# A change to a kernel

A Trainium2 kernel in raw Bass. Each change is traced through the code before it is run; then its result is given, and at the end why.

## The inputs

From the reference program:

~~~python
D_MODEL = 1024
BATCH = 1
SEQ = 2048
DEPTH = 1
CHUNK = 64
HEAD_DIM = 64
ROPE_THETA = 10000.0
EPS = 1e-6
MASK_VALUE = -1e30
BRANCH_W = D_MODEL // 2
N_BRANCH = 3
SWA_HEADS = BRANCH_W // HEAD_DIM
SWA_KV_HEADS = 2
SWA_WINDOW = 128
SWA_WIN_CHUNKS = SWA_WINDOW // CHUNK
DSA_HEADS = BRANCH_W // HEAD_DIM
IDX_HEADS = 4
IDX_DIM = 64
DSA_TOPK_MAX = 256
DSA_QBLOCK = 128
MEM_LEN = 256
MEM_HEADS = 4
MEM_HEAD_DIM = BRANCH_W // MEM_HEADS
A_Q = SWA_HEADS * HEAD_DIM
A_KV = SWA_KV_HEADS * HEAD_DIM
B_Q = DSA_HEADS * HEAD_DIM
B_KV = HEAD_DIM
B_QI = IDX_HEADS * IDX_DIM
B_KI = IDX_DIM
B_WI = IDX_HEADS
C_Q = MEM_HEADS * MEM_HEAD_DIM
GATE_COLS = N_BRANCH * D_MODEL
SPLIT_SIZES = (A_Q, A_KV, A_KV, BRANCH_W,
               B_Q, B_KV, B_KV, B_QI, B_KI, B_WI, BRANCH_W,
               C_Q, BRANCH_W,
               GATE_COLS)
IN_COLS = sum(SPLIT_SIZES)
kernel_name = "hybrid_swa_sink_dsa_memxattn_gated"
_drawn_inputs = setup_inputs
def setup_inputs(seed: int = 0) -> dict:
    key = jax.random.key(seed)
    ks = jax.random.split(key, 12)
    x = jax.random.normal(ks[0], (BATCH, SEQ, D_MODEL), jnp.float32)
    mem = jax.random.normal(ks[1], (BATCH, MEM_LEN, D_MODEL), jnp.float32)
    offsets = jax.random.randint(ks[2], (BATCH, 1), 0, 16, dtype=jnp.int32) * CHUNK
    positions = (jnp.arange(SEQ, dtype=jnp.int32)[None, :] + offsets).astype(jnp.int32)
    g_in = 1.0 + 0.02 * jax.random.normal(ks[3], (DEPTH, D_MODEL), jnp.float32)
    w_in = jax.random.normal(ks[4], (DEPTH, D_MODEL, IN_COLS), jnp.float32) * D_MODEL ** -0.5
    attn_sinks = 0.5 * jax.random.normal(ks[5], (DEPTH, SWA_HEADS), jnp.float32)
    g_mem = 1.0 + 0.02 * jax.random.normal(ks[6], (DEPTH, D_MODEL), jnp.float32)
    w_mem_kv = jax.random.normal(ks[7], (DEPTH, D_MODEL, 2 * BRANCH_W), jnp.float32) * D_MODEL ** -0.5
    w_branch = jax.random.normal(ks[8], (DEPTH, N_BRANCH, BRANCH_W, D_MODEL), jnp.float32) * BRANCH_W ** -0.5
    w_out = jax.random.normal(ks[9], (DEPTH, D_MODEL, D_MODEL), jnp.float32) * D_MODEL ** -0.5
    g_final = 1.0 + 0.02 * jax.random.normal(ks[10], (D_MODEL,), jnp.float32)
    return {'x': x, 'mem': mem, 'positions': positions, 'g_in': g_in, 'w_in': w_in,
            'attn_sinks': attn_sinks, 'g_mem': g_mem, 'w_mem_kv': w_mem_kv,
            'w_branch': w_branch, 'w_out': w_out, 'g_final': g_final}
def setup_inputs(seed=0):
    import zlib
    import numpy as np
    out = dict(_drawn_inputs(seed))
    spreads = {}
    factors = {'g_in': 8.0, 'attn_sinks': 8.0, 'g_mem': 8.0, 'g_final': 2.922}
    for name, (base, spread) in spreads.items():
        noise = np.random.default_rng([zlib.crc32(name.encode()), seed]).standard_normal(out[name].shape)
        drawn = base * np.exp(spread * noise) if base else spread * noise
        out[name] = __import__('jax').numpy.asarray(drawn.astype(out[name].dtype))
    for name, factor in factors.items():
        out[name] = (out[name] * factor).astype(out[name].dtype)
    return out
~~~

## The kernel

This version passes the check below. Parts that the changes do not touch are left out, as marked.

~~~python
from contextlib import ExitStack
import numpy as np
import concourse.bass as bass
from concourse import mybir
F32, F32R, I32 = mybir.dt.float32, mybir.dt.float32r, mybir.dt.int32
ALU = mybir.AluOpType
ACT = mybir.ActivationFunctionType
AX = mybir.AxisListType
P = 128
D, SEQ, MEM = 1024, 2048, 256
KC = D // P
BW = D // 2
BC = BW // P
T = 512
NG = SEQ // T
NT = T // P
CHUNK, HD = 64, 64
# ... lines 18 to 20 left out
MASKED = -1e30
LOWEST = -3.4028234663852886e38
A_Q, A_K, A_V, A_Z = 0, 512, 640, 768
# ... lines 24 to 26 left out
    def __init__(self, kind, role=None, source=None, src=None, which=None, branch=None, g=None, i=None,
                 h=None, m=None, tt=None, of=None, n=None, col=None, kc=None, width=None, moving=None, n_tok=None,
                 first=None, keys=None, chunks=None, groups=None, items=None, parts=None, unit=None,
                 wt=None, u=None, evac=None, used=None, f=None, x=None, y=None, k=None, a=None, tr=None,
                 p=None, before=None, turn_r=None):
        self.kind = kind
        self.role, self.source, self.src, self.which, self.branch, self.g = role, source, src, which, branch, g
        self.i, self.h, self.m, self.tt, self.of, self.col = i, h, m, tt, of, col
        self.kc, self.width, self.moving, self.n_tok, self.first, self.keys = kc, width, moving, n_tok, first, keys
        self.chunks, self.groups, self.items, self.parts, self.unit, self.wt = chunks, groups, items, parts, unit, wt
        self.u, self.evac, self.used, self.f, self.x, self.y = u, evac, used, f, x, y
        self.k, self.a, self.tr, self.p, self.before, self.turn_r, self.n = k, a, tr, p, before, turn_r, n
def order_of_work():
# ... lines 40 to 50 left out
    def unit(role, src, col, kc=KC, width=P, moving="h", n_tok=T, **more):
        st = Step("unit", role=role, src=src, col=col, kc=kc, width=width, moving=moving,
                  n_tok=n_tok, wt=take("wt"), u=take("u"), **more)
        freed(pj_freed, "act", "pj")
        st.evac = pj_freed[-1][1]
        if role in ("kv", "qi", "kiw", "q", "ak", "av", "mv"):
            st.f = take("f")
        if role in ("z", "mk", "cq", "gate"):
# ... lines 59 to 66 left out
    def turned(specs):
        units = []
        for k in range(len(specs) + 2):
            if k < len(specs):
                role, src, col, more = specs[k]
                units.append(unit(role, src, col, **more))
            if k >= 2:
                st = units[k - 2]
                banks = {"kv": 2, "qi": 4, "kiw": 1, "q": 2, "ak": 4}.get(st.role, 0)
                if banks:
                    steps.append(Step("restack", unit=st, tr=take("tr", banks), k=st.k, before=n["stacked"]))
                    n["stacked"] = n["tr"]
            if 1 <= k <= len(specs):
                st = units[k - 1]
                if st.role not in ("av", "mv"):
                    st.k = take("k")
                steps.append(Step("turn", unit=st, tr=take("tr")))
                st.turn_r = steps[-1].tr
# ... lines 85 to 90 left out
    def attention(branch, g):
        if branch == "b":
            items, keys = [(tt, h) for tt in range(NT) for h in range(8)], T * (g + 1)
            chunks = [(c, min(1024, keys - c)) for c in range(0, keys, 1024)]
        else:
# ... lines 96 to 103 stand in the diff
            for c, size in chunks:
                it.chunks.append((c, size, take("s")))
                if branch == "b":
# ... lines 107 to 112 left out
        group.x = n["x"]
# ... lines 114 to 136 left out
    for g in range(NG):
# ... lines 138 to 145 left out
        st = Step("index", g=g, keys=T * (g + 1), parts=[], tr=n["tr"])
        for tt in range(NT):
# ... lines 148 to 160 left out
        attention("c", g)
        branch(2, g)
        for i in range(4):
            unit("z", "w_in", A_Z + i * P, i=i, g=g, y=n["y"])
            if i % 2:
                select_bits(g, 1)
        turned([("ak", "w_in", A_K, dict(g=g)), ("av", "w_in", A_V, dict(g=g))]
               + [("q", "w_in", A_Q + i * P, dict(g=g, i=i, of="a")) for i in range(4)])
        attention("a", g)
        branch(0, g)
        for i in range(4):
            unit("z", "w_in", B_Z + i * P, i=i, g=g, y=n["y"])
        select_bits(g, 10)
        steps.append(Step("select", g=g, keys=T * (g + 1)))
        turned([("q", "w_in", B_Q + i * P, dict(g=g, i=i, of="b")) for i in range(4)])
# ... lines 176 to 182 left out
def hybrid_block(nc, x, mem, positions, g_in, w_in, attn_sinks, g_mem, w_mem_kv, w_branch, w_out,
# ... lines 184 to 194 left out
    with ctx:
        at = [(nc.sbuf_base + 63) // 64 * 64]
        def sb(name, shape, dt=F32, offset=None):
            size = int(np.prod(shape[1:])) * (1 if dt == mybir.dt.uint8 else 4)
            if offset is None:
                offset, at[0] = at[0], at[0] + (size + 31) // 32 * 32
            return nc.alloc_sbuf_tensor_at(name, shape, dt, offset=offset)
        def region(size):
            at[0] += size
            return at[0] - size
        def sem(name):
            return ctx.enter_context(nc.semaphore(name))
# ... lines 207 to 215 stand in the diff
        rows = sb("rows", [P, NT, D], offset=score_at + 2 * SEQ * 4)
        merged_at = region(16384)
# ... lines 218 to 232 stand in the diff
        t2 = sb("t2", [P, T], offset=p_at + 6144)
        stack = sb("stack", [P, 2, 1024], F32R, offset=p_at + 8192)
        rel = sb("rel", [P, 2, 1024], offset=p_at + 8192)
        pt_at = region(8192)
        ptH = sb("ptH", [P, 2, T], F32R, offset=pt_at)
# ... lines 238 to 245 stand in the diff
        wi = sb("wi", [P, NT, 4])
        inv = sb("inv", [P, 32])
        posi, posf = sb("posi", [P, SEQ // P], I32), sb("posf", [P, SEQ // P])
# ... lines 249 to 252 left out
        rden, top, den = (sb(n, [P, 2, NT]) for n in ("rden", "top", "den"))
        snk, esnk, nmx, psum = (sb(n, [P, 2, NT]) for n in ("snk", "esnk", "nmx", "psum"))
        bits = sb("bits", [P, 5, NT], I32)
        ubits, cand, flip, thr, gi = (bits[:, i, :] for i in range(5))
        assert at[0] <= nc.sbuf_usable_end, at[0]
# ... lines 258 to 263 stand in the diff
            return ap.unsqueeze(2).broadcast_to([P, n, 2, HD])
        def tabled(table, n):
            return table[:, :, :].unsqueeze(2).broadcast_to([P, NT, n, 32])
        mKH = memkv[:, 0:1024].rearrange("p (h m) -> p h m", h=4)
        mKL = memkv[:, 1024:2048].rearrange("p (h m) -> p h m", h=4)
        mVH = memkv[:, 2048:3072].rearrange("p (t n) -> p t n", t=2)
        mVL = memkv[:, 3072:4096].rearrange("p (t n) -> p t n", t=2)
        PJ = [ctx.enter_context(nc.psum_tensor(f"PJ{i}", [P, T], F32)) for i in range(2)]
        TR = [ctx.enter_context(nc.psum_tensor(f"TR{i}", [P, T], F32)) for i in range(2)]
        SC = [ctx.enter_context(nc.psum_tensor(f"SC{i}", [P, 1024], F32)) for i in range(2)]
# ... lines 274 to 278 left out
        S = {n: sem(n) for n in names}
# ... lines 280 to 293 left out
        def _(sp):
# ... lines 295 to 308 left out
            for st in steps:
# ... lines 310 to 322 left out
                elif st.kind == "split_m":
                    sp.wait_ge(S["y_lo"], st.y)
                    sp.dma_start(rows[:, :, :], x_v[st.g]).then_inc(S["rows_in"], 16)
                    sp.dma_start(gfin[:, :], g_final.unsqueeze(0).broadcast_to([P, D])).then_inc(S["gfin_in"], 16)
                elif st.kind == "finish":
                    sp.wait_ge(S["out_ready"], st.g + 1)
                    sp.dma_start(out_v[st.g], rows[:, :, :]).then_inc(S["store"], 16)
# ... lines 330 to 334 left out
        def _(pe):
            def transposes(tr, blocks, parts=False):
                if tr >= 2:
                    pe.wait_ge(S["tr_free"], tr - 1)
                for at_col, src in blocks:
                    k, m = src.shape[0], src.shape[1]
                    bank = TR[tr % 2][0:m, at_col:at_col + k]
# ... lines 342 to 351 stand in the diff
                        lhs = qst[:, it.h, it.tt * P:(it.tt + 1) * P]
                        for o in range(0, size, 512):
                            nc.tensor.matmul(bank[:, o:o + 512], lhs, kA[:, c + o:c + o + 512], start=True, stop=False)
                            last = nc.tensor.matmul(bank[:, o:o + 512], lhs, kB[:, c + o:c + o + 512], start=False, stop=True)
                    for tt in range(NT):
                        o = tt * 256
                        tok = slice(tt * P, (tt + 1) * P)
                        if branch == "a":
                            lhs, kv = qst[:, it.h, tok], it.h // 4
                            keys = slice(tt * P, tt * P + 256)
                            nc.tensor.matmul(bank[:, o:o + 256], identR[:, :], wmask[:, 0 if g == 0 and tt == 0 else 1, :],
                                             start=True, stop=False)
                            nc.tensor.matmul(bank[:, o:o + 256], lhs, wkA[:, kv, keys], start=False, stop=False)
                            last = nc.tensor.matmul(bank[:, o:o + 256], lhs, wkB[:, kv, keys], start=False, stop=True)
                        elif branch == "c":
                            qh, ql = qst[:, it.h, tok], qst[:, 4 + it.h, tok]
                            nc.tensor.matmul(bank[:, o:o + 256], qh, mKH[:, it.h, :], start=True, stop=False)
# ... lines 369 to 412 stand in the diff
                if st.kind == "norm":
                    nt = 2 if st.source == "mem" else NT
                    pe.wait_ge(S["scaled"], norms.index(st) + 1)
# ... lines 416 to 418 left out
                elif st.kind == "unit":
                    pe.wait_ge(S["lo_ready"], st.wt + 1)
                    if st.moving == "y":
                        pe.wait_ge(S["y_lo"], st.y)
# ... lines 423 to 449 left out
                elif st.kind == "index":
                    pe.wait_ge(S["tr_free"], st.tr)
                    for tt, h, c, size, s, _ in st.parts:
                        wait_bank(pe, s_freed, s, "s")
                        for o in range(0, size, 512):
                            for i in range(2):
                                last = nc.tensor.matmul(SC[s % 2][:, o:o + 512], qst[:, 4 * i + h, tt * P:(tt + 1) * P],
                                                        kiS[:, c + o:c + o + 512], start=(i == 0), stop=(i == 1))
                        last.then_inc(S["s_full"], 1)
                elif st.kind == "attention":
                    if st.branch == "c":
                        pe.wait_ge(S["mixed"], st.x)
                        if st.g:
# ... lines 463 to 477 stand in the diff
                        tt, half = divmod(j, 2)
                        transposes(st.tr + j, [(m * P, ob[:, 4 * half + m, tt * P:(tt + 1) * P]) for m in range(4)])
        @block.scalar
        def _(act):
            def split_hi(wt):
# ... lines 483 to 486 left out
                nc.scalar.activation(tile_of(wH, un), tile_of(raw, un), ACT.Copy).then_inc(S["hi_ready"], 1)
            n_squares = [0]
            def squares(tiles, src, junk):
                for t in range(tiles):
# ... lines 491 to 493 left out
                    nc.scalar.activation(junk[:, :], src[:, t, :], ACT.Square,
                                         accum_out=ssq[:, t:t + 1]).then_inc(S["squared"], 1)
            def root(n, tiles):
                act.wait_ge(S["var_ready"], n)
                nc.scalar.activation(rstd[:, 0:tiles], var[:, 0:tiles], ACT.Sqrt).then_inc(S["rooted"], 1)
# ... lines 499 to 508 stand in the diff
                    bank = SC[it.chunks[0][2] % 2]
                    for tt in range(NT):
                        cols = slice(tt * 256, tt * 256 + 256)
# ... lines 512 to 524 stand in the diff
            split_hi(1)
            for st in steps:
# ... lines 527 to 539 left out
                elif st.kind == "norm":
                    nt = 2 if st.source == "mem" else NT
                    for k in range(KC):
                        act.wait_ge(S["tr_full"], st.tr + k + 1)
                        nc.scalar.activation(hH[:, k, 0:nt * P], TR[(st.tr + k) % 2][:, 0:nt * P], ACT.Copy,
                                             scale=gcol[:, 0 if st.source == "mem" else 1, k:k + 1]).then_inc(S["h_hi"], 1)
                elif st.kind == "unit":
# ... lines 547 to 568 left out
                    elif st.role == "gate":
                        nc.scalar.activation(sg[:, st.x % 2, :], bank, ACT.Sigmoid).then_inc(S["act_pj"], 1)
                    elif st.role == "up":
                        nc.scalar.activation(ub[:, (st.x + 1) % 2, :], PJ[(st.u + 1) % 2][:, :], ACT.Copy).then_inc(S["act_pj"], 1)
                    elif st.role == "out":
                        nc.scalar.activation(ob[:, st.m, :], bank, ACT.Copy).then_inc(S["act_pj"], 1)
                elif st.kind == "turn":
                    turn_r.append(st.tr)
                elif st.kind == "restack":
                    un = st.unit
                    act.wait_ge(S["roped"], st.k + 1)
                    if st.k:
                        act.wait_ge(S["tr_full"], st.before)
# ... lines 582 to 584 left out
                    else:
                        last = nc.scalar.activation(stack_view(0, nh), twice(t1_heads(nh), NT * nh), ACT.Copy)
                    last.then_inc(S["stack_hi"], 1)
                elif st.kind == "index":
                    for tt, h, c, size, s, n in st.parts:
                        act.wait_ge(S["s_full"], s + 1)
                        if n >= 2:
                            act.wait_ge(S["rel_used"], n - 1)
# ... lines 593 to 605 stand in the diff
                elif st.kind == "split_m":
                    act.wait_ge(S["mixed"], st.x)
                    for half in range(2):
                        nc.scalar.activation(hH[:, 4 * half:4 * half + 4, :], merged[:, 4 * half:4 * half + 4, :],
                                             ACT.Copy).then_inc(S["m_hi"], 1)
# ... lines 611 to 616 left out
        def _(pool):
            done = [0]
            def link(ins):
                done[0] += 1
                ins.then_inc(S["pool_step"], 1)
                pool.wait_ge(S["pool_step"], done[0])
            def split_lo(wt):
# ... lines 624 to 633 stand in the diff
            link(nc.gpsimd.memset(wmask[0:64, :, 192:256].bitcast(F32), MASKED))
            link(nc.gpsimd.memset(wmask[64:128, :, 0:128].bitcast(F32), MASKED))
# ... lines 636 to 645 stand in the diff
                if st.kind == "unit":
                    if st.wt + 2 < len(units):
# ... lines 648 to 651 left out
                    if st.role == "mk":
                        nc.gpsimd.tensor_tensor(mKL[:, st.h, :], b, mKH[:, st.h, :].bitcast(F32), ALU.subtract).then_inc(S["mixed"], 1)
                    elif st.role == "cq":
                        nc.gpsimd.tensor_tensor(qst[:, 4 + st.i, :], b, qst[:, st.i, :].bitcast(F32), ALU.subtract).then_inc(S["mixed"], 1)
                    elif st.role == "z":
# ... lines 657 to 660 left out
                        nc.gpsimd.tensor_tensor(zs[:, st.i, :], a, b, ALU.mult).then_inc(S["mixed"], 1)
                    elif st.role == "up":
                        for half in range(2):
# ... lines 664 to 666 left out
                            if st.first:
                                nc.gpsimd.tensor_tensor(sum_m, a, b, ALU.mult).then_inc(S["mixed"], 1)
# ... lines 669 to 671 left out
                elif st.kind == "restack":
# ... lines 673 to 675 left out
                    hi = stack_view(0, nh).bitcast(F32)
                    if un.role in ("q", "kiw"):
                        last = nc.gpsimd.tensor_tensor(stack_view(0, nh)[:, :, 1, :], t1_heads(nh), hi[:, :, 0, :], ALU.subtract)
                    else:
                        last = nc.gpsimd.tensor_tensor(stack_view(1, nh), twice(t1_heads(nh), NT * nh), hi, ALU.subtract)
                    last.then_inc(S["stack_lo"], 1)
# ... lines 682 to 688 stand in the diff
                    pool.wait_ge(S["y_hi"], st.y + 1)
                    nc.gpsimd.tensor_tensor(ysL[:, :, :], zs[:, :, :], ysH[:, :, :].bitcast(F32), ALU.subtract).then_inc(S["y_lo"], 1)
                elif st.kind == "split_m":
                    for half in range(2):
                        pool.wait_ge(S["m_hi"], 2 * st.g + half + 1)
                        ms = slice(4 * half, 4 * half + 4)
                        last = nc.gpsimd.tensor_tensor(hL[:, ms, :], merged[:, ms, :], hH[:, ms, :].bitcast(F32), ALU.subtract)
                    last.then_inc(S["m_lo"], 1)
        @block.vector
        def _(dve):
            done = [0]
            def link(ins):
                done[0] += 1
                ins.then_inc(S["dve_step"], 1)
                dve.wait_ge(S["dve_step"], done[0])
            TT, TS, STT = nc.vector.tensor_tensor, nc.vector.tensor_scalar, nc.vector.scalar_tensor_tensor
# ... lines 705 to 720 left out
            def tables(g):
# ... lines 722 to 729 left out
                for i in range(2):
# ... lines 731 to 739 left out
                    TS(folded, folded, 3.1415925, -3.1415925, ALU.min, ALU.max).then_inc(S["ang_ready"], 1)
            def rope(un, tr, k):
                bank = TR[tr % 2]
                dve.wait_ge(S["tr_full"], tr + 1)
                cols = bank[:, 0:NT * P].rearrange("p (t c) -> p t c", t=NT)
                nh = 1 if un.role in ("kv", "kiw") else 2
                if k:
# ... lines 747 to 755 stand in the diff
                src4 = cols[:, :, 0:nh * HD].rearrange("p t (n c) -> p t n c", c=32)
                t1v = t1[:, 0:NT * nh * HD].rearrange("p (t n c) -> p t n c", t=NT, c=32)
                t2v = t2[:, 0:NT * nh * HD].rearrange("p (t n c) -> p t n c", t=NT, c=32)
                TT(t1v, src4, tabled(cos, n), ALU.mult)
# ... lines 760 to 766 left out
                TT(a[:, :, 1, :], a[:, :, 1, :], b[:, :, 1, :], ALU.add).then_inc(S["roped"], 1)
            def put(tr, dst):
                dve.wait_ge(S["tr_full"], tr + 1)
                nc.vector.tensor_copy(dst, TR[tr % 2][:, :]).then_inc(S["tr_free"], 1)
            def window_values(un, tr):
                dve.wait_ge(S["tr_full"], tr + 1)
                if un.role == "av":
                    dst = wv[:, HD + 2 * P:HD + 10 * P].rearrange("p (n c) -> p n c", c=P)
                    src = TR[tr % 2][:, :].rearrange("p (n c) -> p n c", c=HD)
                    hi, lo = dst[:, :, 0:HD], dst[:, :, HD:P]
                else:
                    src = TR[tr % 2][:, 0:MEM].rearrange("p (n c) -> p n c", c=P)
                    hi, lo = (m[:, :, un.h * P:(un.h + 1) * P] for m in (mVH, mVL))
                link(nc.vector.tensor_copy(hi, src))
                TT(lo, src, hi.bitcast(F32), ALU.subtract).then_inc(S["tr_free"], 1)
            def masked(it, i):
# ... lines 783 to 789 stand in the diff
                    dve.wait_ge(S["dve_s"], s_freed[s][1])
                    highest = top[:, a, 0:1]
                    if i:
                        link(TT(highest, highest, top[:, a, 1:2], ALU.max))
                    TS(nmx[:, a, 0:1], highest, -HD ** -0.5, None, ALU.mult).then_inc(S["p_sub"], 1)
            def maxima(it, branch):
                a, s = it.a % 2, it.chunks[0][2]
                dve.wait_ge(S["s_full"], s + 1)
                sc = SC[s % 2][:, :].rearrange("p (t c) -> p t c", t=NT)
                link(nc.vector.tensor_reduce(top[:, a, :], sc, AX.X, ALU.max))
                if branch == "a":
                    link(TS(top[:, a, :], top[:, a, :], HD ** -0.5, sink[:, it.h:it.h + 1], ALU.mult, ALU.max))
                    link(TS(nmx[:, a, :], top[:, a, :], -1.0, None, ALU.mult))
# ... lines 803 to 816 stand in the diff
                    sums = den[:, a, :]
                nc.vector.reciprocal(rden[:, a, :], sums).then_inc(S["rden_ready"], 1)
            def turned_lo(it, j):
                tr, p = it.tr + j, it.p + j
                dve.wait_ge(S["pt_hi"], p + 1)
                TT(ptL[:, p % 2, :], TR[tr % 2][:, :], ptH[:, p % 2, :].bitcast(F32), ALU.subtract).then_inc(S["tr_free"], 1)
            def gated(it, branch):
                dve.wait_ge(S["pv_done"], it.p + it.groups)
                if branch == "c":
                    rows, tile, tok = slice(0, P), it.h, slice(0, T)
                else:
# ... lines 828 to 833 stand in the diff
                link(STT(thr, flip, -2 ** 31, bits_in, ALU.bitwise_or, ALU.bitwise_xor))
            def counts(keys, compare):
                for b in range(NT):
                    link(TS(above[:, 0:keys], score[:, b, 0:keys], thr.bitcast(F32)[:, b:b + 1], 0.0, compare, ALU.add,
                            accum_out=cnt[:, b:b + 1]))
# ... lines 839 to 869 left out
            dve.wait_ge(S["consts"], 1)
            link(nc.vector.tensor_copy(posf[:, :], posi[:, :]))
            for st in steps:
                if st.kind == "prepare":
# ... lines 874 to 877 left out
                    last.then_inc(S["scaled"], 1)
                    if st.source == "x":
                        tables(st.g)
                elif st.kind == "norm":
                    n, nt = norms.index(st), 2 if st.source == "mem" else NT
                    for k in range(KC):
                        dve.wait_ge(S["h_hi"], n * KC + k + 1)
                        STT(hL[:, k, 0:nt * P], TR[(st.tr + k) % 2][:, 0:nt * P],
                            gcol[:, 0 if st.source == "mem" else 1, k:k + 1], hH[:, k, 0:nt * P].bitcast(F32),
                            ALU.mult, ALU.subtract).then_inc(S["tr_free"], 1)
                elif st.kind == "turn":
# ... lines 889 to 898 stand in the diff
                        rope(un, st.tr, un.k)
                elif st.kind == "restack":
                    un = st.unit
                    tok = slice(un.g * T, (un.g + 1) * T)
# ... lines 903 to 914 left out
                elif st.kind == "index":
                    for tt, h, c, size, s, m in st.parts:
# ... lines 917 to 926 left out
                        if h == 3 and c + size == st.keys:
                            link(bar(st.g, tt, st.keys, LOWEST))
                elif st.kind == "bit":
                    threshold_bit(st.keys, st.i)
                elif st.kind == "select":
# ... lines 932 to 963 stand in the diff
                        tt, half = divmod(j, 2)
                        dve.wait_ge(S["tr_full"], st.tr + j + 1)
                        row = rows[:, tt, half * T:(half + 1) * T]
                        TT(row, TR[(st.tr + j) % 2][:, :], row, ALU.add).then_inc(S["tr_free"], 1)
                    inverse_rms(NT)
                    dve.wait_ge(S["gfin_in"], 16 * (st.g + 1))
                    for t in range(NT):
                        last = STT(rows[:, t, :], rows[:, t, :], rstd[:, t:t + 1], gfin[:, :], ALU.mult, ALU.mult)
                    last.then_inc(S["out_ready"], 1)
# ... lines 973 to 989 left out
~~~

## The check

Each version is built for the chip and then run in the instruction-level simulator with its race detector on. The run must end, and the outputs must be finite and agree with the reference within bounds. A version can fail by a data race, a semaphore race, a deadlock, NaN or inf, wrong values, a read of memory that it has not written, or a refusal by the build. The simulator fills memory that was never written with NaN and refuses most reads of bytes that still belong to an earlier tile.

## Change 1, to the kernel above

~~~diff
--- before.py
+++ after.py
@@ -96,8 +96,11 @@
             items, keys = [(None, h) for h in range(4 if branch == "c" else 8)], 256
             chunks = [(0, NT * 256)]
         group = Step("attention", branch=branch, g=g, keys=keys, items=[])
+        group.n = min(4, 3 * SEQ // keys) if branch == "b" else 2
         for tt, h in items:
             it = Step("item", tt=tt, h=h, a=take("a"), u=take("u"), chunks=[])
+            it.i = len(group.items) % group.n
+            it.keys = keys
             freed(pj_freed, "dve", "pj")
             it.used = pj_freed[-1][1]
             it.n = take("b_items" if branch == "b" else "ac_items")
@@ -207,9 +210,8 @@
         hH, hL = sb("hH", [P, KC, T], F32R), sb("hL", [P, KC, T], F32R)
         raw, wH, wL = (sb(n, [P, 2, KC, P], d) for n, d in (("raw", F32), ("wH", F32R), ("wL", F32R)))
         kA, kB, kiS = (sb(n, [P, SEQ], F32R) for n in ("kA", "kB", "kiS"))
-        vS = sb("vS", [P, HD + SEQ // P * P], F32R)
-        wkA, wkB = sb("wkA", [P, 2, P + T], F32R), sb("wkB", [P, 2, P + T], F32R)
-        wv = sb("wv", [P, HD + (NT + 1) * 2 * P], F32R)
+        vS = sb("vS", [P, SEQ // P, 3, HD], F32R)
+        ckA, ckB, cv = (sb(n, [P, 2, P], F32R) for n in ("ckA", "ckB", "cv"))
         score_at = region(NT * SEQ * 4)
         score = sb("score", [P, NT, SEQ], offset=score_at)
         squared_rows = sb("squared_rows", [P, D], offset=score_at + SEQ * 4)
@@ -218,15 +220,18 @@
         merged = sb("merged", [P, KC, T], offset=merged_at)
         ob = sb("ob", [P, KC, T], offset=merged_at)
         memkv = sb("memkv", [P, 4096], F32R, offset=merged_at)
-        ysH, ysL = sb("ysH", [P, BC, T], F32R), sb("ysL", [P, BC, T], F32R)
+        ys_at = region(16384)
+        ysH, ysL = sb("ysH", [P, BC, T], F32R, ys_at), sb("ysL", [P, BC, T], F32R, ys_at + 8192)
+        wkA, wkB = (sb(n, [P, 2, P + T], F32R, ys_at + o) for n, o in (("wkA", 0), ("wkB", 5120)))
+        wv = sb("wv", [P, HD + (NT + 1) * 2 * P], F32R, ys_at + 10240)
         zs_at = region(8192)
         zs = sb("zs", [P, BC, T], offset=zs_at)
         gfin = sb("gfin", [P, D], offset=zs_at)
         qst_at = region(16384)
         qst = sb("qst", [P, 8, T], F32R, offset=qst_at)
         junk = sb("junk", [P, D], offset=qst_at)
-        p_at = region(16384)
-        prob = sb("prob", [P, 2, SEQ], offset=p_at)
+        p_at = region(3 * SEQ * 4)
+        prob = sb("prob", [P, 3, SEQ], offset=p_at)
         xs = sb("xs", [P, NT, D], offset=p_at)
         fT = sb("fT", [P, 2, T], offset=p_at)
         t1 = sb("t1", [P, T], offset=p_at + 4096)
@@ -238,8 +243,10 @@
         ptL = sb("ptL", [P, 2, T], F32R, offset=pt_at + 4096)
         sg = sb("sg", [P, 2, T], offset=pt_at)
         ub = sb("ub", [P, 2, T], offset=pt_at + 4096)
-        ident = sb("ident", [P, P])
-        above = sb("above", [P, SEQ], mybir.dt.uint8)
+        above_at = region(SEQ)
+        above = sb("above", [P, SEQ], mybir.dt.uint8, offset=above_at)
+        made = sb("made", [P, P], offset=above_at)
+        rsum = sb("rsum", [P, 2 * P], offset=above_at + 512)
         cos, sin = sb("cos", [P, NT, 32]), sb("sin", [P, NT, 32])
         wmask = sb("wmask", [P, 2, 256], F32R)
         identR = sb("identR", [P, P], F32R)
@@ -258,6 +265,9 @@
         ang, turns, folded = (score[:, 0, i * 128:(i + 1) * 128].rearrange("p (t j) -> p t j", t=NT) for i in range(3))
         def t1_heads(nh):
             return t1[:, 0:NT * nh * HD].rearrange("p (n c) -> p n c", c=HD)
+        def held(it, branch, of=None):
+            size = it.keys if branch == "b" else SEQ
+            return prob[:, :, :].rearrange("p a c -> p (a c)")[:, it.i * size:it.i * size + (it.keys if branch == "b" else 1024)]
         def stack_view(which, nh):
             return stack[:, which, 0:NT * nh * P].rearrange("p (n a c) -> p n a c", a=2, c=HD)
         def twice(ap, n):
@@ -342,10 +352,10 @@
                     if parts:
                         last = nc.tensor.transpose(bank.bitcast(F32R), src, identR[0:k, 0:k])
                     else:
-                        last = nc.tensor.transpose(bank, src, ident[0:k, 0:k])
+                        last = nc.tensor.transpose(bank, src, identR[0:k, 0:k].bitcast(F32))
                 last.then_inc(S["tr_full"], 1)
-            def scores(it, branch, g):
-                for c, size, s in it.chunks:
+            def scores(it, branch, g, chunks=(0, 1)):
+                for c, size, s in [it.chunks[i] for i in chunks if i < len(it.chunks)]:
                     wait_bank(pe, s_freed, s, "s")
                     bank = SC[s % 2]
                     if branch == "b":
@@ -369,44 +379,43 @@
                             nc.tensor.matmul(bank[:, o:o + 256], qh, mKL[:, it.h, :], start=False, stop=False)
                             last = nc.tensor.matmul(bank[:, o:o + 256], ql, mKH[:, it.h, :], start=False, stop=True)
                     last.then_inc(S["s_full"], 1)
-            def values(it, branch):
-                slot = prob[:, it.a % 2, :]
-                pe.wait_ge(S["p_ready" if branch == "b" else "p_ready_ac"], it.n + 1)
-                for j in range(it.groups + 1):
-                    if j < it.groups:
-                        if branch == "b":
-                            cols = [(4 * j + i) * P for i in range(4)]
-                        else:
-                            cols = [tt * 256 + j * P for tt in range(NT)]
-                        transposes(it.tr + j, [(i * P, slot[:, c:c + P]) for i, c in enumerate(cols)])
-                    if j >= 1:
-                        products(it, branch, j - 1)
+            def turned(it, branch, j):
+                slot = held(it, branch)
+                if j == 0:
+                    if branch == "b":
+                        pe.wait_ge(S["p_exp"], it.a + 1)
+                    else:
+                        pe.wait_ge(S["p_ready_ac"], it.n + 1)
+                if branch == "b":
+                    cols = [(4 * j + i) * P for i in range(4)]
+                else:
+                    cols = [tt * 256 + j * P for tt in range(NT)]
+                transposes(it.tr + j, [(i * P, slot[:, c:c + P]) for i, c in enumerate(cols)])
             def products(it, branch, j):
                 if j == 0:
                     wait_bank(pe, pj_freed, it.u, "pj")
                 pe.wait_ge(S["tr_free"], it.tr + j + 1)
                 H, L = ptH[:, (it.p + j) % 2, :], ptL[:, (it.p + j) % 2, :]
                 bank, odd = PJ[it.u % 2], it.h % 2
-                rows = P if odd or branch == "c" else HD
                 end = j == it.groups - 1
-                if branch == "c":
-                    vh, vl = mVH[:, j, it.h * P:(it.h + 1) * P], mVL[:, j, it.h * P:(it.h + 1) * P]
-                    for i, (v, p) in enumerate(((vh, H), (vl, H), (vh, L))):
-                        last = nc.tensor.matmul(bank[:, :], v, p, start=(j == 0 and i == 0), stop=(end and i == 2))
-                else:
-                    for b in range(4):
-                        if branch == "b":
-                            src, base, col = vS, (4 * j + b) * P, 0
-                        else:
-                            src, base, col = wv, ((b + j) * 2 + it.h // 4) * P, b * P
-                        vh = src[:, base:base + P] if odd else src[:, HD + base:2 * HD + base]
-                        vl = src[:, HD + base:HD + base + P] if odd else src[:, 2 * HD + base:3 * HD + base]
-                        p = slice(b * P, (b + 1) * P)
-                        for i, (v, pr) in enumerate(((vh, H), (vl, H), (vh, L))):
-                            last = nc.tensor.matmul(bank[0:rows, col:col + P], v, pr[:, p],
-                                                    start=(j == 0 and b == 0 and i == 0),
-                                                    stop=(end and i == 2 and (branch == "a" or b == 3)),
-                                                    skip_group_check=True)
+                for b in range(1 if branch == "c" else 4):
+                    p = slice(b * P, (b + 1) * P)
+                    if branch == "c":
+                        vh, vl = mVH[:, j, it.h * P:(it.h + 1) * P], mVL[:, j, it.h * P:(it.h + 1) * P]
+                        col, p = slice(0, T), slice(0, T)
+                    elif branch == "b":
+                        v = vS[:, 4 * j + b, :, :].rearrange("p a c -> p (a c)")
+                        vh, vl = v[:, 0:P], v[:, P:P + HD]
+                        col = slice(0, P)
+                    else:
+                        base, col = ((b + j) * 2 + it.h // 4) * P, p
+                        vh = wv[:, base:base + P] if odd else wv[:, HD + base:2 * HD + base]
+                        vl = wv[:, HD + base:HD + base + P] if odd else wv[:, 2 * HD + base:3 * HD + base]
+                    last_block = end and (branch != "b" or b == 3)
+                    for i, (v, pr) in enumerate(((vh, H), (vl, H), (vh, L))):
+                        m = HD if (branch == "a" and not odd) or (branch == "b" and i == 1) else P
+                        last = nc.tensor.matmul(bank[0:m, col], v, pr[:, p], start=(j == 0 and b == 0 and i == 0),
+                                                stop=(last_block and i == 2), skip_group_check=True)
                 last.then_inc(S["pv_done"], 1)
             pe.wait_ge(S["consts"], 1)
             for st in steps:
@@ -463,15 +472,20 @@
                             pe.wait_ge(S["mem_in"], 16 * st.g)
                     else:
                         pe.wait_ge(S["tr_free"], st.items[0].tr)
-                    n_items = len(st.items)
-                    scores(st.items[0], st.branch, st.g)
-                    scores(st.items[1], st.branch, st.g)
-                    for i, it in enumerate(st.items):
-                        if st.branch != "b" and i + 2 < n_items:
-                            scores(st.items[i + 2], st.branch, st.g)
-                        values(it, st.branch)
-                        if st.branch == "b" and i + 2 < n_items:
-                            scores(st.items[i + 2], st.branch, st.g)
+                    items, branch = st.items, st.branch
+                    scores(items[0], branch, st.g)
+                    scores(items[1], branch, st.g)
+                    behind = None
+                    for i, it in enumerate(items):
+                        for j in range(it.groups):
+                            turned(it, branch, j)
+                            if behind:
+                                products(behind[0], branch, behind[1])
+                            behind = (it, j)
+                            if i + 2 < len(items):
+                                scores(items[i + 2], branch, st.g, [c for c in range(2) if min(2 * c, it.groups - 1) == j])
+                    if behind:
+                        products(behind[0], branch, behind[1])
                 elif st.kind == "finish":
                     pe.wait_ge(S["act_pj"], st.evac)
                     for j in range(2 * NT):
@@ -499,10 +513,10 @@
             def exps(it, branch, keys):
                 act.wait_ge(S["p_sub"], it.a + 1)
                 scale = (P if branch == "c" else HD) ** -0.5
-                slot = prob[:, it.a % 2, :]
+                slot = held(it, branch)
                 if branch == "b":
-                    nc.scalar.activation(slot[:, 0:keys], slot[:, 0:keys], ACT.Exp, bias=nmx[:, it.a % 2, 0:1],
-                                         scale=scale, accum_out=psum[:, it.a % 2, 0:1]).then_inc(S["p_exp"], 1)
+                    nc.scalar.activation(slot, slot, ACT.Exp, bias=nmx[:, it.a % 2, 0:1],
+                                         scale=scale).then_inc(S["p_exp"], 1)
                 else:
                     if branch == "a":
                         nc.scalar.activation(esnk[:, it.a % 2, :], snk[:, it.a % 2, :], ACT.Exp)
@@ -512,13 +526,12 @@
                         last = nc.scalar.activation(slot[:, cols], bank[:, cols], ACT.Exp, bias=nmx[:, it.a % 2, tt:tt + 1],
                                                     scale=scale, accum_out=psum[:, it.a % 2, tt:tt + 1])
                     last.then_inc(S["p_exp"], 1)
-            def turned_hi(it):
-                for j in range(it.groups):
-                    tr, p = it.tr + j, it.p + j
-                    act.wait_ge(S["tr_full"], tr + 1)
-                    if p >= 2:
-                        act.wait_ge(S["pv_done"], p - 1)
-                    nc.scalar.activation(ptH[:, p % 2, :], TR[tr % 2][:, :], ACT.Copy).then_inc(S["pt_hi"], 1)
+            def turned_hi(it, j):
+                tr, p = it.tr + j, it.p + j
+                act.wait_ge(S["tr_full"], tr + 1)
+                if p >= 2:
+                    act.wait_ge(S["pv_done"], p - 1)
+                nc.scalar.activation(ptH[:, p % 2, :], TR[tr % 2][:, :], ACT.Copy).then_inc(S["pt_hi"], 1)
             turn_r = []
             n_prepared = n_root = 0
             split_hi(0)
@@ -593,13 +606,15 @@
                         nc.scalar.activation(rel[:, n % 2, 0:size], SC[s % 2][:, 0:size], ACT.Relu).then_inc(S["act_s"], 1)
                 elif st.kind == "attention":
                     act.wait_ge(S["mixed"], st.x)
-                    ahead = 1 if st.branch == "b" else 2
-                    for it in st.items[:ahead]:
+                    items, b = st.items, st.branch == "b"
+                    ahead = 1 if b else 2
+                    for it in items[:ahead]:
                         exps(it, st.branch, st.keys)
-                    for i, it in enumerate(st.items):
-                        turned_hi(it)
-                        if i + ahead < len(st.items):
-                            exps(st.items[i + ahead], st.branch, st.keys)
+                    for i, it in enumerate(items):
+                        for j in range(it.groups):
+                            turned_hi(it, j)
+                            if j == min(1, it.groups - 1) and i + ahead < len(items):
+                                exps(items[i + ahead], st.branch, st.keys)
                 elif st.kind == "split_y":
                     act.wait_ge(S["dve_pj"], st.used)
                     nc.scalar.activation(ysH[:, :, :], zs[:, :, :], ACT.Copy).then_inc(S["y_hi"], 1)
@@ -624,10 +639,10 @@
                 un = units[wt]
                 pool.wait_ge(S["hi_ready"], wt + 1)
                 nc.gpsimd.tensor_tensor(tile_of(wL, un), tile_of(raw, un), tile_of(wH, un).bitcast(F32), ALU.subtract).then_inc(S["lo_ready"], 1)
-            link(nc.gpsimd.memset(ident[:, :], 0.0))
-            link(nc.gpsimd.affine_select(out=ident[:, :], in_=ident[:, :], compare_op=ALU.not_equal, fill=1.0,
+            link(nc.gpsimd.memset(made[:, :], 0.0))
+            link(nc.gpsimd.affine_select(out=made[:, :], in_=made[:, :], compare_op=ALU.not_equal, fill=1.0,
                                          base=0, pattern=[[-1, P]], channel_multiplier=1))
-            link(nc.gpsimd.tensor_copy(identR[:, :], ident[:, :]))
+            link(nc.gpsimd.tensor_copy(identR[:, :], made[:, :]))
             link(nc.gpsimd.memset(wmask[:, :, :].bitcast(F32), 0.0))
             link(nc.gpsimd.memset(wmask[0:64, 0, 0:128].bitcast(F32), MASKED))
             link(nc.gpsimd.memset(wmask[0:64, 1, 0:64].bitcast(F32), MASKED))
@@ -636,10 +651,10 @@
             freq = np.power(np.float32(THETA), -np.arange(32, dtype=np.float32) * 2 / HD).astype(np.float32)
             for j in range(32):
                 link(nc.gpsimd.memset(inv[:, j:j + 1], float(freq[j])))
-            link(nc.gpsimd.memset(vS[:, 0:HD].bitcast(F32), 0.0))
-            link(nc.gpsimd.memset(wv[:, 0:HD + 2 * P].bitcast(F32), 0.0))
-            link(nc.gpsimd.memset(wkA[:, :, 0:P].bitcast(F32), 0.0))
-            nc.gpsimd.memset(wkB[:, :, 0:P].bitcast(F32), 0.0).then_inc(S["consts"], 1)
+            link(nc.gpsimd.memset(vS[:, :, 1, :].bitcast(F32), 1.0))
+            for carried in (ckA, ckB, cv):
+                last = nc.gpsimd.memset(carried[:, :, :].bitcast(F32), 0.0)
+            last.then_inc(S["consts"], 1)
             split_lo(0)
             split_lo(1)
             for st in steps:
@@ -682,7 +697,7 @@
                 elif st.kind == "attention" and st.branch != "b":
                     for it in st.items:
                         pool.wait_ge(S["rden_ready"], it.n + 1)
-                        pr = prob[:, it.a % 2, 0:1024].rearrange("p (t c) -> p t c", t=NT)
+                        pr = held(it, st.branch).rearrange("p (t c) -> p t c", t=NT)
                         nc.gpsimd.tensor_tensor(pr, pr, rden[:, it.a % 2, :].unsqueeze(2).broadcast_to([P, NT, 256]),
                                                 ALU.mult).then_inc(S["p_ready_ac"], 1)
                 elif st.kind == "split_y":
@@ -747,9 +762,9 @@
                     dve.wait_ge(S["stack_hi"], k)
                     dve.wait_ge(S["stack_lo"], k)
                 if un.role == "kv":
-                    dst = vS[:, HD + un.g * T:HD + (un.g + 1) * T].rearrange("p (t c) -> p t c", t=NT)
-                    link(nc.vector.tensor_copy(dst[:, :, 0:HD], cols[:, :, HD:P]))
-                    TT(dst[:, :, HD:P], cols[:, :, HD:P], dst[:, :, 0:HD].bitcast(F32), ALU.subtract)
+                    hi, lo = (vS[:, un.g * NT:(un.g + 1) * NT, part, :] for part in (0, 2))
+                    link(nc.vector.tensor_copy(hi, cols[:, :, HD:P]))
+                    TT(lo, cols[:, :, HD:P], hi.bitcast(F32), ALU.subtract)
                 elif un.role == "kiw":
                     TS(wi[:, :, :], cols[:, :, HD:HD + 4], 2.0 ** -4, None, ALU.mult)
                 n = 2 * nh
@@ -783,7 +798,7 @@
                 a = it.a % 2
                 c, size, s = it.chunks[i]
                 dve.wait_ge(S["s_full"], s + 1)
-                nc.vector.tensor_tensor_reduce(prob[:, a, c:c + size], SC[s % 2][:, 0:size],
+                nc.vector.tensor_tensor_reduce(held(it, "b")[:, c:c + size], SC[s % 2][:, 0:size],
                                                score[:, it.tt, c:c + size], 1.0, LOWEST, ALU.add,
                                                ALU.max, top[:, a, i:i + 1]).then_inc(S["dve_s"], 1)
                 if i + 1 == len(it.chunks):
@@ -803,14 +818,9 @@
                     TS(snk[:, a, :], nmx[:, a, :], sink[:, it.h:it.h + 1], None, ALU.add).then_inc(S["p_sub"], 1)
                 else:
                     TS(nmx[:, a, :], top[:, a, :], -P ** -0.5, None, ALU.mult).then_inc(S["p_sub"], 1)
-            def reciprocals(it, branch, keys):
+            def reciprocals(it, branch):
                 a = it.a % 2
                 dve.wait_ge(S["p_exp"], it.a + 1)
-                if branch == "b":
-                    link(nc.vector.reciprocal(rden[:, a, 0:1], psum[:, a, 0:1]))
-                    slot = prob[:, a, 0:keys]
-                    TS(slot, slot, rden[:, a, 0:1], None, ALU.mult).then_inc(S["p_ready"], 1)
-                    return
                 sums = psum[:, a, :]
                 if branch == "a":
                     link(TT(den[:, a, :], sums, esnk[:, a, :], ALU.add))
@@ -828,6 +838,12 @@
                     rows, tile = slice(HD * (it.h % 2), HD * (it.h % 2) + HD), it.h // 2
                     tok = slice(0, T) if it.tt is None else slice(it.tt * P, (it.tt + 1) * P)
                 z = zs[rows, tile, tok]
+                if branch == "b":
+                    bank = PJ[it.u % 2]
+                    link(nc.vector.reciprocal(rsum[0:HD, 0:P], bank[HD:P, 0:P]))
+                    link(TT(rsum[rows, P:2 * P], bank[0:HD, 0:P], rsum[0:HD, 0:P], ALU.mult))
+                    TT(z, z, rsum[rows, P:2 * P], ALU.mult).then_inc(S["dve_pj"], 1)
+                    return
                 TT(z, PJ[it.u % 2][rows, 0:tok.stop - tok.start], z, ALU.mult).then_inc(S["dve_pj"], 1)
             def as_float(bits_in):
                 link(TS(flip, bits_in, 31, 0x7FFFFFFF, ALU.arith_shift_right, ALU.bitwise_xor))
@@ -889,10 +905,11 @@
                     un = st.unit
                     if un.role == "kv":
                         dve.wait_ge(S["sin_ready"], 2 * un.g + 2)
-                    if un.role == "ak" and un.g:
-                        nc.vector.tensor_copy(wkA[:, :, 0:P], wkA[:, :, T:T + P].bitcast(F32))
-                        nc.vector.tensor_copy(wkB[:, :, 0:P], wkB[:, :, T:T + P].bitcast(F32))
-                        nc.vector.tensor_copy(wv[:, HD:HD + 2 * P], wv[:, HD + NT * 2 * P:HD + (NT + 1) * 2 * P].bitcast(F32))
+                    if un.role == "ak":
+                        nc.vector.tensor_copy(wkA[:, :, 0:P], ckA[:, :, :].bitcast(F32))
+                        nc.vector.tensor_copy(wkB[:, :, 0:P], ckB[:, :, :].bitcast(F32))
+                        nc.vector.tensor_copy(wv[:, HD:HD + 2 * P], cv[:, :, :].rearrange("p a c -> p (a c)").bitcast(F32))
+                        nc.vector.memset(wv[:, 0:HD].bitcast(F32), 0.0)
                     if un.role in ("av", "mv"):
                         window_values(un, st.tr)
                     else:
@@ -932,32 +949,34 @@
                     select(st.g, st.keys)
                 elif st.kind == "attention":
                     dve.wait_ge(S["mixed"], st.x)
-                    items = st.items
-                    if st.branch == "b":
-                        for c in range(len(items[0].chunks)):
-                            masked(items[0], c)
-                        for i, it in enumerate(items):
-                            reciprocals(it, "b", st.keys)
-                            for j in range(it.groups):
-                                turned_lo(it, j)
-                                if i + 1 < len(items):
-                                    if j == 0:
-                                        masked(items[i + 1], 0)
-                                    if len(it.chunks) == 2 and j == it.groups // 2:
-                                        masked(items[i + 1], 1)
-                            gated(it, "b")
-                    else:
-                        maxima(items[0], st.branch)
-                        maxima(items[1], st.branch)
-                        reciprocals(items[0], st.branch, None)
-                        for i, it in enumerate(items):
-                            if i + 2 < len(items):
-                                maxima(items[i + 2], st.branch)
-                            if i + 1 < len(items):
-                                reciprocals(items[i + 1], st.branch, None)
-                            for j in range(it.groups):
-                                turned_lo(it, j)
-                            gated(it, st.branch)
+                    items, branch = st.items, st.branch
+                    def front(i, c):
+                        if i < len(items) and c < len(items[i].chunks):
+                            if branch == "b":
+                                masked(items[i], c)
+                            else:
+                                maxima(items[i], branch)
+                    for i in range(2):
+                        front(i, 0)
+                        front(i, 1)
+                    if branch != "b":
+                        reciprocals(items[0], branch)
+                    for i, it in enumerate(items):
+                        if branch != "b" and i + 1 < len(items):
+                            reciprocals(items[i + 1], branch)
+                        for j in range(it.groups):
+                            turned_lo(it, j)
+                            if j == 0 and i:
+                                gated(items[i - 1], branch)
+                            for c in range(2):
+                                if min(2 * c + 1, it.groups - 1) == j:
+                                    front(i + 2, c)
+                    if branch == "a":
+                        nc.vector.tensor_copy(ckA[:, :, :], wkA[:, :, T:T + P].bitcast(F32))
+                        nc.vector.tensor_copy(ckB[:, :, :], wkB[:, :, T:T + P].bitcast(F32))
+                        nc.vector.tensor_copy(cv[:, :, :].rearrange("p a c -> p (a c)"),
+                                              wv[:, HD + NT * 2 * P:HD + (NT + 1) * 2 * P].bitcast(F32))
+                    gated(items[-1], branch)
                 elif st.kind == "finish":
                     dve.wait_ge(S["rows_in"], 16 * (st.g + 1))
                     for j in range(2 * NT):
~~~

### Trace

1. Hunks in order.
 - Planner: `group.n`, `it.i`, `it.keys`, the slot indices for `prob`.
 - Buffers: `vS` becomes [P,16,3,64]; new `ckA`, `ckB`, `cv`; `wkA`, `wkB`, `wv` move into `ys_at` with `ysH`/`ysL`; `prob` gets a third row; `made` and `rsum` share bytes with `above`; `ident` goes.
 - `held()` selects the slot.
 - PE: `scores` by chunk, `values` replaced by `turned`/`products`, ones columns in the branch b stationary, products one group behind.
 - ACT: `exps` without `accum_out` in b, `turned_hi` per group.
 - Pool: initial memsets, `held` in the multiply.
 - DVE: `vS` parts, `masked`, `reciprocals` without b, `gated` with `rsum`, carried copies at turn `ak` and after attention a, a new attention loop.

2. Space in bytes: `vS` 8448 to 12288 (+3840); `ckA`, `ckB`, `cv` +3072; `wkA`, `wkB`, `wv` -(5120+5120+5376) = -15616; `prob` +8192; `ident` -512. The sum is -1024. The overlay needs 10240+5376 = 15616 of 16384. `made` takes bytes 0–511 of `above`, `rsum` 512–1535 of 2048. Space closes.

3. Do the slots fit, and is each free when rewritten? Keys 512, 1024, 1536, 2048 give `group.n` 4, 4, 4, 3; 4*1536 = 3*2048 = 6144 floats, all of `prob`. With n = 3, `front(i + 2, 0)` overwrites item i-1 after `turned_lo(it, 1)` of item i. That follows `pt_hi`, hence `tr_full` of a transpose issued after every transpose of item i-1; the Trainium skill's TensorE page says matmuls complete in program order. For a and c, offsets 0 and 2048 repeat every two items, and `exps(items[i + 2])` follows `turned_hi(it, 1)`. Closed.

4. Is there a cycle in the pipeline? Keys 2048, groups 4, two chunks. PE runs `turned(i,0)`, the last products of i-1, then chunk 0 of i+2 (s = 2i+4), which needs the bank freed by s = 2i+2. DVE frees that at item i-1, j = 1, which needs only transposes, scores and products already issued. Chunk 1 at j = 2 needs the masking at item i-1, j = 3, likewise earlier. `gated(items[i - 1])` waits for products that PE issues straight after `turned(i,0)`, before any score wait. ACT's `exps(i+1)` follows `turned_hi(i,1)`, needing `pv_done >= p - 1`; those products come after the previous transpose. For keys 512 (groups 1) every event is at j = 0: `turned(i,0)`, products i-1, scores i+2; no wait points forward. The last item skips `front` and ends with the trailing products. No cycle.

5. Are the softmax sums of b right? `v[:, 0:P]` is [V high, ones] and `v[:, P:P+HD]` is V low. Rows 64–127 collect sums of H and of L, rows 0–63 the numerator. The first matmul has `start` and m = 128, so bits are cleared on all four quadrants; the 64-row matmul touches only rows 0–63. The ones are memset before `consts`. `gated` moves rows 64–127 to `rsum[0:HD]` with a link, multiplies one PSUM and one SBUF operand with a link, then takes two SBUF operands that both start at `rows`. Legal and correct.

6. Is `rsum` or `made` overwritten too soon? `made` is last read by the linked copy into `identR`, before `consts`; `above` and `rsum` are written by DVE after its `consts` wait. Pool's three unlinked memsets write different buffers, and each Q7 core finishes its share of one before the next, so the last one's completion covers them. Closed.

7. The overlay, leaving side. After attention a, DVE copies `wkA`, `wkB`, `wv` into `ck*`, then runs `gated(items[-1])`, which increments `dve_pj`. `split_y` on ACT waits `dve.pj` through `act.wait_ge(S["dve_pj"], st.used)` before writing `ysH`. DVE is strict FIFO, and PE's reads of `wkA` and `wv` are covered by that gating's `pv_done` wait. Closed on this side.

8. The overlay, entering side. The planner's order is `attention("c", g)`, `branch(2, g)`, four `z` units with two `select_bits(g, 1)`, then `turned([("ak", ...` . In branch 2 ACT writes `ysH`, Pool writes `ysL`, and PE's units with `moving == "y"` read both. What makes DVE wait for those reads before it writes the same bytes?
 The turn on DVE reads `un = st.unit`, a wait only for `kv`, then at once for `ak`: `nc.vector.tensor_copy(wkA[:, :, 0:P], ckA[:, :, :].bitcast(F32))`, the `wkB` and `wv` copies, and the memset of `wv[:, 0:HD]`. The wait `dve.wait_ge(S["tr_full"], tr + 1)` is inside `rope`, after these four writes.

9. Could an earlier DVE wait cover it? DVE's last wait in attention c is `gated(items[-1])` on `pv_done`. That same gating is what releases ACT's `split_y`, so `ysH` has not even been written then. In branch 2 the printed evacuations are by ACT (`sg`, `ub`) and the products by Pool (`sum_m`); the printed DVE dispatch has `prepare`, `norm`, `turn`, `restack`, `index`, `bit`, `select`, `attention`, `finish`, none of them for units or `split_y`. The `bit` steps run `counts` on `score`, DVE's own work. The body of `threshold_bit` is left out, but its arguments are keys and a bit index, so nothing printed ties it to the PE's `y` units.

10. Overlap in bytes, g = 0: `wkA[:, 0, 0:128]` is bytes 0–511 of `ys_at`, `wkA[:, 1, 0:128]` bytes 2560–3071, both inside `ysH` (0–8191). `wkB[:, 0, 0:128]` at 5120 is in `ysH`; its second half starts at 7680. `wv` at 10240 is in `ysL`. DVE therefore writes while ACT or Pool writes the split halves, or while PE streams them through the `up` units, with no semaphore between. DVE has only short threshold passes to do, PE a whole branch of projections. The later `tr_full` wait of `rope` protects the columns `P:P+T` but not these.

11. The consequence if no detector looked: the carried columns would be overwritten by `ysH`, or `ysH` by the carried columns, giving wrong values. The race detector sees the unordered pair first, already in the first group.

12. Forecast: slots, pipeline, sums and space close. The unordered write at turn `ak` into the bytes of `ysH`/`ysL` remains, and comes before any output comparison. The only doubt is an ordering in omitted lines. A data race is expected.

Verdict before the run: it fails with a data race (chance of passing: 10 in 100).

### Result

The version failed with a data race.

~~~text
RaceCondition: Single-core race (core 0)
WRITE(wkA_69) without proper synchronization with prior op READ(ysH_67) which is Pool instruction #92, but this WRITE is only synchronized with Pool instructions through #91.
Prior Instruction I-24163 :  PL TensorTensor wait:S[y_hi]>=1 out=[dt.float32r@ysL_68_set:[[2048, 128], [1, 2048]]] in=[dt.float32@zs_72_set:[[2048, 128], [1, 2048]], dt.float32@ysH_67_set:[[2048, 128], [1, 2048]]] op=AluOpType.subtract  update:S[y_lo]++1
Current Instruction I-26002 : DVE TensorCopy wait:S[dve_step]>=165 out=[dt.float32r@wkA_69_set:[[1280, 128], [640, 2], [1, 128]]] in=[dt.float32@ckA_58_set:[[256, 128], [1, 256]]] 
~~~

## Trying a fix

Steps 8 to 10 found it: Pool's subtract I-24163, update y_lo, reads ysH_67 as Pool #92; DVE's copy I-26002 into wkA_69 waits only for dve_step 165, hence Pool through #91. DVE needs an order after Pool's and PE's uses of `ysH` and `ysL`.

~~~diff
--- before.py
+++ after.py
@@ -907,4 +907,5 @@
                         dve.wait_ge(S["sin_ready"], 2 * un.g + 2)
                     if un.role == "ak":
+                        dve.wait_ge(S["tr_full"], st.tr + 1)
                         nc.vector.tensor_copy(wkA[:, :, 0:P], ckA[:, :, :].bitcast(F32))
                         nc.vector.tensor_copy(wkB[:, :, 0:P], ckB[:, :, :].bitcast(F32))
~~~

PE issues the `ak` transposes after all branch 2 units, of which the `up` units wait for `y_lo`; so `tr_full` at `st.tr + 1` orders the three copies and the memset after ACT's, Pool's and PE's uses of both halves. `rope` makes the same wait next, so no cycle and no new count arise. Space is unchanged. The risk left is a second fault in the new pipeline or in left-out lines; a pass is expected. Chance of passing: 86 in 100.

The patched version passed the check.

The pass confirms that the one wait closes the race and that the check finds no second fault; the patched version was not run on a chip. It cures: the wait orders the four writes and gives up only their overlap with PE's earlier work. Placing them after the wait inside `rope` would also do. One slip in the cause: "hence Pool through #91". The `dve_step` wait orders DVE behind itself; the Pool count comes from DVE's earlier waits. That the `y` units lie inside `branch(2, g)` rests on left-out lines, which the forecast states flatly.

## Why change 1 failed

The rule that decides the case is on the Trainium skill's architecture page: engines synchronize only through semaphores, and unsynchronized access to the same memory is a real hazard. Before the change the window buffers had bytes of their own. The carried copies then had to follow PE's reads of the previous group's window, which DVE's earlier `pv_done` waits covered, and needed no order after the uses of `ysH` and `ysL`. A chip would have the same hazard; corrupted values there were not run.

The trace in hindsight. Step 8 decided it, with step 10 placing the carried columns inside `ysH` and `ysL`. The message confirms the overlap with Pool as the other engine.

Step 9 rests partly on the omitted body of `threshold_bit`; the message settles that nothing there ordered DVE behind that Pool read. The pass of the patched version also settles, for the simulator, the slots, the wait cycle and the ones columns of steps 3 to 5. PE's reads of both halves, which the message does not name, are ordered by the same `tr_full` wait, since PE issues the `ak` transposes after its `y` units.

To carry over. When a change moves buffers onto bytes another phase uses, find for each engine's first write to those bytes in the new phase the waits, direct or through a chain, that order it after every other engine's reads and writes of the old contents. Check that they stand before that write, not inside a helper called after it.
